# A change to a kernel

A Trainium2 kernel in raw Bass. Each change is traced through the code before it is run; then its result is given, and at the end why.

## The inputs

From the reference program:

~~~python
D_MODEL = 1024
BATCH = 1
SEQ = 512
DEPTH = 1
GRID_W = 64
CTX_LEN = 256
N_Q_HEADS = 8
N_KV_HEADS = 2
HEAD_DIM = 64
GROUP = N_Q_HEADS // N_KV_HEADS
ATTN_DIM = N_Q_HEADS * HEAD_DIM
KV_DIM = N_KV_HEADS * HEAD_DIM
CONV_DIM = D_MODEL - ATTN_DIM
MIX_DIM = ATTN_DIM + CONV_DIM
CONV_K = 3
OFF_K = ATTN_DIM
OFF_V = OFF_K + KV_DIM
OFF_B = OFF_V + KV_DIM
OFF_C = OFF_B + CONV_DIM
OFF_U = OFF_C + CONV_DIM
MIX_IN_DIM = OFF_U + CONV_DIM
D_FF = 2816
N_MOD = 9
ROPE_THETA = 10000.0
Q_BLOCK = 128
ATTN_SCALE = HEAD_DIM ** -0.5
EPS = 1e-6
D_MIX = D_MODEL
RET_HEADS = 4
RET_WIDTH = D_MIX // 2
RET_DK = RET_WIDTH // RET_HEADS
RET_DV = RET_WIDTH // RET_HEADS
GLA_HEADS = 4
GLA_WIDTH = D_MIX - RET_WIDTH
GLA_DV = GLA_WIDTH // GLA_HEADS
GLA_DK = GLA_DV // 2
GLA_RANK = 16
GLA_GATE_NORM = 16.0
CHUNK = 64
ROPE_BASE = 10000.0
N_KEYS = 128
N_EXPERTS = N_KEYS * N_KEYS
PEER_HEADS = 8
PEER_TOPK = 16
PEER_DQ = 256
PEER_BLOCK = 128
N_MOD_2 = 6
IN_COLS = sum(IN_SIZES)
def setup_inputs(seed=0):
    out = dict(first_inputs(seed))
    for name, value in second_inputs(seed + 1).items():
        if name != "x":
            out[name + "_2"] = value
    return out
def setup_inputs(seed=0):
    import zlib
    import numpy as np
    out = dict(_drawn_inputs(seed))
    spreads = {}
    factors = {'norm_ffn1': 4.836,
     'q_norm': 8.0,
     'k_norm': 8.0,
     'attn_out_norm': 3.888,
     'conv_out_norm': 3.896,
     'norm_ffn2': 5.283,
     'norm1_w_2': 5.11,
     'norm2_w_2': 4.561,
     'gla_gk_bias_f_2': 7.121,
     'gla_gk_bias_b_2': 7.716,
     'norm_f_w_2': 2.837}
    for name, (base, spread) in spreads.items():
        noise = np.random.default_rng([zlib.crc32(name.encode()), seed]).standard_normal(out[name].shape)
        drawn = base * np.exp(spread * noise) if base else spread * noise
        out[name] = __import__('jax').numpy.asarray(drawn.astype(out[name].dtype))
    for name, factor in factors.items():
        out[name] = (out[name] * factor).astype(out[name].dtype)
    return out
~~~

## The kernel

This version passes the check below. Parts that the changes do not touch are left out, as marked.

~~~python
from contextlib import ExitStack
import concourse.bass as bass
import numpy as np
from concourse import mybir
F32 = mybir.dt.float32
F32R = mybir.dt.float32r
U32 = mybir.dt.uint32
I32 = mybir.dt.int32
ALU = mybir.AluOpType
ACT = mybir.ActivationFunctionType
AX_X = mybir.AxisListType.X
ds = bass.ds
P = 128
D = 1024
KD = D // P
T = 512
C = 256
TC = T + C
# ... lines 19 to 22 left out
W_RING = 4
TILE = KD * P
# ... lines 25 to 28 left out
MOD_COLS = 4 * P
# ... lines 30 to 44 left out
CHUNK = 64
NCH = T // CHUNK
GATE_NORM = 16.0
PEER_H, PEER_K, N_KEYS = 8, 16, 128
# ... lines 49 to 51 left out
BATCH = 2
# ... lines 53 to 79 left out
TILE_OF, TILE_END = {}, []
# ... lines 81 to 90 left out
    TILE_OF[_stage] = len(TILE_END)
# ... lines 92 to 138 left out
N_DX, N_DC = 896, 640
N_DIST = T + N_DC
# ... lines 141 to 147 left out
def constants():
    t = np.zeros((P, N_CONST), np.float32)
    def put(name, value):
        at, n = CONST[name]
# ... lines 152 to 156 left out
    pairs, halves = np.zeros((P, P)), np.zeros((P, P))
# ... lines 158 to 183 left out
    dist = np.arange(N_DIST)[None, :] - 384 - p[:, None]
# ... lines 185 to 205 left out
    for name, (at, n) in ROWS.items():
# ... lines 207 to 221 left out
def build(nc, a, out):
    with ExitStack() as ctx:
# ... lines 224 to 230 left out
        def sem(name):
            return ctx.enter_context(nc.semaphore(name))
        acc = pb("acc", [P, 4, 512])
        mod_ps = pb("mod_ps", [P, 512])
        sums = pb("sums", [P, 2, 512])
# ... lines 236 to 240 left out
        modw, modw_parts = sb_split("modw", 2 * TILE)
# ... lines 242 to 247 left out
        squares, squares_parts = sb_split("squares", 2 * TC)
        rstd, rstd_parts = sb_split("rstd", TC)
        tmp, tmp_parts = sb_split("tmp", TC)
        logs = tmp
        dec = sb("dec", 80)
        gkup = sb("gkup", 2 * 256, parts=32)
        small = sb("small", 24)
        modrows, modrows_parts = sb_split("modrows", MOD_COLS)
        def c_(name, parts=P):
            at, n = CONST[name]
            return cst[0:parts, at:at + n]
# ... lines 259 to 262 left out
        x_ = resid[:, :].rearrange("p (j t) -> p j t", j=KD)
# ... lines 264 to 277 left out
        sq = squares[:, :].rearrange("p (s t) -> p s t", s=2)
        total = hid[:, 2 * KD * TC - T:]
        first_total = wring[:, SLOT:SLOT + TC]
        def ar(at, *shape):
            n = int(np.prod(shape))
            v = arena[:, at:at + n]
            if len(shape) == 2:
                return v.rearrange("p (a b) -> p a b", a=shape[0])
            if len(shape) == 3:
                return v.rearrange("p (a b c) -> p a b c", a=shape[0], b=shape[1])
            return v
        def hi(at, *shape):
            n = int(np.prod(shape))
            v = hid[:, at:at + n]
            if len(shape) == 2:
                return v.rearrange("p (a b) -> p a b", a=shape[0])
            if len(shape) == 3:
                return v.rearrange("p (a b c) -> p a b c", a=shape[0], b=shape[1])
            return v
# ... lines 297 to 323 left out
        def probT(part, side):
            if part == 0:
                return ar(15368 if side else 11272, 6, 2 * P)
            return hi((part % 2 * 2 + side) * 6 * 2 * P, 6, 2 * P)
        cos_pairs, sin_pairs, turned = ar(15368, T), ar(15368 + T, T), ar(15368 + 2 * T, T)
        v_features = ar(11272, TC)
        yT = ar(0, KD, T)
        rq, rk, rv = ar(4096, 4, T), ar(6144, 4, TC), ar(9216, 6, 512)
        gv, gk = ar(12288, 6, 512), ar(15360, 2, TC)
        gq = modw[:, 0:2 * T].rearrange("p (a t) -> p a t", a=2)
        lr = modw[0:32, 2 * T:2 * T + TC]
        dist, cos_halves, sin_halves = hi(0, N_DIST), ar(2048, T), ar(2048 + T, T)
# ... lines 336 to 349 stand in the diff
        pq = [resid[:, 5120 + T * i:5120 + T * (i + 1)] for i in range(2)]
        s_all = ar(8192, 4, 2048)
        xb = [resid[:, 4096:5120], resid[:, 5120:6144], arena[:, 8192:9216], arena[:, 9216:10240]]
        lo_at = min(SPARE) * TILE
        pair = ([hid[:, 4096:6144]] + [arena[:, 2 * D * i:2 * D * (i + 1)] for i in range(4)]
                + [wring[:, at:at + 2 * D] for at in (lo_at, SLOT + lo_at, 2 * TILE - lo_at, SLOT + 2 * TILE - lo_at)]
                + [modw[:, 0:2 * D], hid[:, 6144:8192], hid[:, 8192:10240], resid[:, 2048:4096]])
        N_PAIRS = len(pair)
        kTr = modw[:, 0:2048].rearrange("p (a n) -> p a n", a=16)
# ... lines 359 to 381 left out
        w_loaded = [sem(f"w_loaded{i}") for i in range(W_RING)]
# ... lines 383 to 391 left out
        sq_ready, sq_used, rstd_ready = sem("sq_ready"), sem("sq_used"), sem("rstd_ready")
# ... lines 393 to 397 left out
        normed = sem("normed")
# ... lines 399 to 401 left out
        probT_ready, probT_act, probT_dve = sem("probT_ready"), sem("probT_act"), sem("probT_dve")
        o_ready, o_copied = sem("o_ready"), sem("o_copied")
        mods_ready, conv_ready = sem("mods_ready"), sem("conv_ready")
        pairs_loaded, halves_loaded = sem("pairs_loaded"), sem("halves_loaded")
        swapped_ready, swapped_used = sem("swapped_ready"), sem("swapped_used")
# ... lines 407 to 413 stand in the diff
        top_ready, p_exp_ready, topk_step = sem("top_ready"), sem("p_exp_ready"), sem("topk_step")
        dots_done, gelu_ready, weights_ready = sem("dots_done"), sem("gelu_ready"), sem("weights_ready")
        diag_ready, up_used = sem("diag_ready"), sem("up_used")
        ssq_ready, fstd_ready, fin_ready = sem("ssq_ready"), sem("fstd_ready"), sem("fin_ready")
        out_stored, inv_ready = sem("out_stored"), sem("inv_ready")
        block = ctx.enter_context(nc.Block())
        class Tally:
            def __init__(self):
                self.sq = self.job = self.step = 0
        def pairs(eng, steps, body, first=0):
# ... lines 424 to 434 left out
        def _(pe):
            n = Tally()
            for p in range(2):
                pe.sem_inc(acc_free[p], 1)
# ... lines 439 to 441 left out
            def product(o, w, x, k, last):
                return nc.tensor.matmul(o, w, x, start=(k == 0), stop=(k == last))
            def stat_tile(j, tiles, t, weights, only=None, into=None):
                pe.wait_ge(sq_ready, n.sq + 1)
                if j == 0 and n.job:
                    pe.wait_ge(rstd_ready, n.job)
# ... lines 448 to 453 left out
                mm.then_inc(sq_used, 1)
# ... lines 455 to 457 left out
            def stat(tiles, t, weights):
                for j in range(tiles):
                    stat_tile(j, tiles, t, weights)
            def total_stat(weights):
                pe.wait_ge(sq_ready, n.sq + 1)
                pe.wait_ge(rstd_ready, n.job)
                product(sums[:, 0, :], weights, total, 0, 0).then_inc(sq_used, 1)
# ... lines 465 to 476 left out
            def mod_add(pairs):
                pe.wait_ge(mod_used, pairs * QUARTERS)
# ... lines 479 to 496 left out
            def first_stat():
                pe.wait_ge(sq_ready, n.sq + 1)
                for hf in range(2):
                    mm = product(sums[:, hf, 0:HALF], c_("mean1024"), first_total[:, hf * HALF:(hf + 1) * HALF], 0, 0)
                mm.then_inc(sq_used, 1)
# ... lines 502 to 603 left out
            def feature_pair(u, s, high, low, arriving, order=range(KD), behind_first=lambda: None):
                banks = [begin(u), begin(u + 1)]
# ... lines 606 to 679 left out
            def turn(u):
                pe.wait_ge(prob_ready, u + 1)
                if u == 0:
                    pe.wait_ge(rstd_ready, n.job)
# ... lines 684 to 689 left out
            def outputs(part, blocks):
                both, half = part // 2, part % 2
                if blocks[0] == 0:
                    pe.wait_ge(probT_act, 4 * (part + 1))
                    pe.wait_ge(probT_dve, 4 * (part + 1))
                    if half == 0 and both:
                        pe.wait_ge(o_copied, 2 * both)
# ... lines 697 to 739 left out
                feature_tile(UNIT["rq"] + t, s + t, hi768r, lo768r)
# ... lines 741 to 744 left out
            def swapped_halves(t):
# ... lines 746 to 749 left out
                nc.tensor.matmul(mod_ps[:, :], c_("swap_halves"), src, start=True, stop=True).then_inc(swapped_ready, 1)
# ... lines 751 to 754 left out
                feature_tile(UNIT["gq"] + t, s + 16 + t, hi768r, lo768r)
                swapped_halves(4 + t)
            for t in range(2):
                feature_tile(UNIT["gk"] + t, s + 18 + t, hi768r, lo768r, HALF, 2)
# ... lines 759 to 780 left out
            def ret_outputs(u):
                h, r = u // 6, u % 6
                emptied(pe, RET_UNIT[u])
                if r == 0 and h >= 2:
                    pe.wait_ge(o_copied, 8 + h - 1)
                mm = product(outs[h % 2][:, :], rv[:, r, h * P:(h + 1) * P], retP[:, u % 2, :], r, 5)
                mm.then_inc(o_ready, 1)
            for u in range(25):
                if u < 24:
# ... lines 790 to 800 stand in the diff
                    pe.wait_ge(gla_kd, 2 * d + pr + 1)
                    b = begin(base + pr)
                    for r in range(6):
# ... lines 804 to 809 stand in the diff
                for pr in range(2):
                    for hh in range(2):
                        h, at = 2 * pr + hh, pr * P + hh * 64
                        for r in range(2):
                            mm = product(acc[hh * 64:hh * 64 + 64, b, pr * P:(pr + 1) * P], gkd_tok[:, 4 + r, at:at + 64],
                                         gv[:, 4 + r, h * P:(h + 1) * P], r, 1)
                mm.then_inc(acc_ready, 1)
                for pr in range(2):
                    b = begin(base + 3 + pr)
                    for c in range(NCH):
                        rows = slice(64 * (c % 2), 64 * (c % 2) + 64)
                        for hh in range(2):
                            h, at = 2 * pr + hh, pr * P + hh * 64
                            mm = nc.tensor.matmul(acc[hh * 64:hh * 64 + 64, b + c % 2, (c // 2) * P:(c // 2 + 1) * P],
                                                  gkd_tok[rows, c // 2, at:at + 64], gv[rows, c // 2, h * P:(h + 1) * P],
                                                  start=True, stop=True)
                    mm.then_inc(acc_ready, 1)
                def gla_out(h):
                    emptied(pe, base + 5 + h)
                    for r in range(4):
                        nc.tensor.matmul(banks[h][:, r * P:(r + 1) * P], gv[:, r, h * P:(h + 1) * P],
                                         gP[d][:, h % 2, r * P:(r + 1) * P], start=(d == 0 and r == 0), stop=False,
# ... lines 832 to 838 stand in the diff
                    pe.wait_ge(sq_ready, n.sq + 1)
                    if h >= 2:
                        pe.wait_ge(rstd_ready, n.job - 1)
# ... lines 842 to 853 stand in the diff
                        emptied(pe, base + 3)
                        emptied(pe, base + 4)
                    else:
                        gla_out(h - 1)
                        if d == 1 and h >= 2:
                            gla_stat(h - 2)
                gla_out(3)
            gla_stat(2)
            feature_pair(UNIT["w_out"], TILE_OF["w_out"], y_hir, yTr, (y_ready, 8), behind_first=lambda: gla_stat(3))
            for t in range(2, KD):
                feature_tile(UNIT["w_out"] + t, TILE_OF["w_out"] + t, y_hir, yTr)
# ... lines 865 to 948 left out
        def _(act):
            n = Tally()
            def link(ins):
                n.step += 1
                ins.then_inc(act_step, 1)
                act.wait_ge(act_step, n.step)
            def run(o, i, func, **kw):
                return nc.scalar.activation(o, i, func, **kw)
# ... lines 957 to 965 left out
            def stat(tiles, t, source, used=0, meanwhile=(), only=None):
                for j in range(tiles):
                    x1 = source(j)
                    if n.sq >= 2:
                        act.wait_ge(sq_used, n.sq - 1 if only is None else n.sq)
                    run(sq[:, n.sq % 2 if only is None else only, 0:t], x1, ACT.Square).then_inc(sq_ready, 1)
                    n.sq += 1
                for s in meanwhile:
                    high_part(s)
                act.wait_ge(sq_used, n.sq)
                o, mean = (logs[:, 0:T], sums[:, 0, :]) if t == T else (halves(logs[:, :]), sums[:, :, 0:HALF])
                link(run(o, mean, ACT.Ln, bias=c_("eps")))
                if used:
                    act.wait_ge(normed, used)
                run(rstd[:, 0:t], logs[:, 0:t], ACT.Exp, scale=-0.5).then_inc(rstd_ready, 1)
            def squared(x1, t):
                if n.sq >= 2:
                    act.wait_ge(sq_used, n.sq - 1)
                run(sq[:, n.sq % 2, 0:t], x1, ACT.Square).then_inc(sq_ready, 1)
                n.sq += 1
            def inverse(t, used, of=None, later=0):
                act.wait_ge(sq_used, n.sq - later)
                o, mean = (logs[:, 0:T], sums[:, 0, :] if of is None else of) if t == T else (halves(logs[:, :]), sums[:, :, 0:HALF])
                link(run(o, mean, ACT.Ln, bias=c_("eps")))
                if used:
                    act.wait_ge(normed, used)
                run(rstd[:, 0:t], logs[:, 0:t], ACT.Exp, scale=-0.5).then_inc(rstd_ready, 1)
# ... lines 993 to 1010 left out
            def high_part(s, turn=0):
                p, loads = (RING[s], LOADS[s]) if isinstance(turn, int) else (s % W_RING, turn + (s // W_RING + 1))
                act.wait_ge(w_loaded[p], loads * 16)
                cols, blocks = 32 if s == TILE_OF["w_out"] - 1 else P, 6 if isinstance(turn, int) and s in SHORT_TILES else KD
                run(Whir[:, p, 0:blocks, 0:cols], Wlo[:, p, 0:blocks, 0:cols], ACT.Copy).then_inc(w_high, 1)
# ... lines 1016 to 1163 left out
            def exponential(u):
# ... lines 1165 to 1169 left out
                run(prob_by_bank(u), acc[:, b:b + 2, 0:HALF].rearrange("p a (r n) -> p a r n", r=3), ACT.Exp, scale=-1.0,
                    bias=small[:, u % 2:u % 2 + 1], accum_out=small[:, 2 + u % 2:3 + u % 2]).then_inc(exp_ready, 1)
            def turned_half(u):
# ... lines 1173 to 1175 left out
                run(probT(u // 4, u % 2)[:, 0:3, u // 2 % 2 * P:(u // 2 % 2 + 1) * P],
                    sums[:, 0, 0:HALF].rearrange("p (r n) -> p r n", r=3), ACT.Copy).then_inc(probT_act, 1)
            for v in range(16 + 4):
# ... lines 1179 to 1191 left out
                if v >= 7 and v % 4 == 3:
                    both = (v - 7) // 4
                    act.wait_ge(o_ready, 2 * (both + 1))
                    run(mixT[:, both, :], misc[:, :], ACT.Copy).then_inc(o_copied, 2)
            def heads(j):
                act.wait_ge(o_copied, 8)
                return mixT[:, j, :]
            act.wait_ge(o_copied, 8)
            for j in range(4, KD):
                act.wait_ge(normed, j + 2)
                high_of(mix_hir, mixT, j)
            stat(4, T, heads)
            for j in range(4):
                act.wait_ge(normed, 9 + j + 1)
# ... lines 1206 to 1261 left out
            for t in range(2):
                take("gk", t, halves(gk[:, t, :]), cols=TC)
                ahead(s0 + 18 + t)
            both("gv", s0 + 20, gv)
            for t in range(4):
                if t == 0:
                    act.wait_ge(copied, 5 + 8)
                take("gg", t, yT[:, 4 + t, :], ACT.Silu)
# ... lines 1270 to 1305 stand in the diff
            def gla_gates(d):
                act.wait_ge(gla_arg, 2 * d + 1)
                run(gla_decay[d],
                    gG[d][:, :, 0:T].rearrange("p a (c i) -> p a c i", i=CHUNK)[:, :, :, CHUNK - 1],
                    ACT.Exp, scale=1.0 / GATE_NORM)
                e, g = (gE[0], gG[0]) if d == 0 else (gkd[1], gE[1])
                run(e[:, :, 0:T], g[:, :, 0:T], ACT.Exp, scale=1.0 / GATE_NORM).then_inc(gla_exp, 1)
            def gla_inverse_gates(d):
                act.wait_ge(gla_qk, 6 * d + 4)
                e, g = (gE[0], gG[0]) if d == 0 else (gkd[1], gE[1])
                run(e[:, :, 0:T], g[:, :, 0:T], ACT.Exp, scale=-1.0 / GATE_NORM).then_inc(gla_exp, 1)
            def gla_state_gates(d):
                act.wait_ge(gla_arg, 2 * d + 2)
                run(gE[d], gE[d], ACT.Exp, scale=1.0 / GATE_NORM).then_inc(gla_exp, 1)
            def gla_tokens(d):
                for pr in range(2):
                    u = UNIT[f"gla{d}"] + pr
# ... lines 1323 to 1340 stand in the diff
            gla_tokens(1)
            banks = [mod_ps[:, :], misc[:, :], sums[:, 0, :], sums[:, 1, :]]
            def gla_squared(h):
                act.wait_ge(gla_o, 4 + h + 1)
                squared(banks[h], T)
            def gla_inverse(h, later):
                act.wait_ge(sq_used, n.sq - later)
                act.wait_ge(rstd_ready, 16 + h)
# ... lines 1349 to 1355 stand in the diff
            gla_squared(0)
            act.wait_ge(normed, 13 + 4)
            for h in range(4):
                high_of(y_hir, yT, h)
            gla_squared(1)
            gla_inverse(0, 1)
# ... lines 1362 to 1385 left out
            def softmax_exp(i):
                act.wait_ge(top_ready, i + 1)
                run(p_exp, p_top, ACT.Exp, bias=p_neg, accum_out=p_sum).then_inc(p_exp_ready, 1)
            def expert_weights(i, b):
                part = slice(b * BATCH, (b + 1) * BATCH)
                first = i * PEER_K + b * BATCH
                act.wait_ge(dots_done, first + BATCH)
                run(p_act[:, part], p_dot[:, part], ACT.Gelu).then_inc(gelu_ready, 1)
                act.wait_ge(weights_ready, first // BATCH + 1)
                for n in range(first, first + BATCH):
                    if n >= N_DIAG:
                        act.wait_ge(up_used, n - N_DIAG + 1)
                    run(diag[n % N_DIAG], ident, ACT.Copy, scale=p_w[:, n % PEER_K:n % PEER_K + 1]).then_inc(diag_ready, 1)
            def final_std(t):
                act.wait_ge(ssq_ready, t + 1)
                run(p_std, p_ssq, ACT.Sqrt, scale=1.0 / D, bias=c_("eps")).then_inc(fstd_ready, 1)
# ... lines 1402 to 1461 left out
        def _(dve):
            n = Tally()
            V = nc.vector
            def link(ins):
                n.step += 1
                ins.then_inc(dve_step, 1)
                dve.wait_ge(dve_step, n.step)
# ... lines 1469 to 1477 left out
            def stat():
                n.job += 1
                dve.wait_ge(rstd_ready, n.job)
            def scale_context(norm, count, high, low, part, tile):
                for j in range(KD + 1):
# ... lines 1483 to 1485 left out
                    if j >= 1:
                        dve.wait_ge(hc_high, KD * count + j)
                        V.scalar_tensor_tensor(part[:, j - 1, T:TC], low[:, j - 1, T:TC], mod[:, tile + j - 1, 1:2], high[:, j - 1, T:TC],
                                               ALU.add, ALU.subtract).then_inc(hc_ready, 1)
            def add_part(job, j, t=T, into=total):
                dve.wait_ge(part_ready, KD * job + j + 1)
                if j >= 2:
                    dve.wait_ge(part_added, (KD - 2) * job + j - 1)
                V.tensor_tensor(into, into, sq[:, j % 2, 0:t], ALU.add).then_inc(part_added if j < KD - 1 else sq_ready, 1)
            def scale(norm, high, low, part, t, tile, x=x_):
                kinds = ((0, 0, T), (1, T, TC))[:2 if norm == 0 else 1]
                for j in range(KD + 1):
                    if j < KD:
                        for c, lo, up_to in kinds:
                            ins = V.scalar_tensor_tensor(low[:, j, lo:up_to], x[:, j, lo:up_to], gain[:, norm, j, c:c + 1], rstd[:, lo:up_to],
                                                         ALU.mult, ALU.mult)
                        ins.then_inc(h_scaled, 1)
                    if j >= 1:
                        dve.wait_ge(h_high, 8 * norm + j)
                        for c, lo, up_to in kinds:
                            ins = V.scalar_tensor_tensor(part[:, j - 1, lo:up_to], low[:, j - 1, lo:up_to],
# ... lines 1507 to 1511 left out
            def modulation(stage, turned, first, last, gain_of, half_of):
# ... lines 1513 to 1516 left out
                for norm, name, tile in gain_of:
                    ins = V.scalar_tensor_tensor(gain[:, norm], mod[:, tile:tile + KD, :], 1.0,
# ... lines 1519 to 1530 left out
            def mod_quarter(x):
# ... lines 1532 to 1534 left out
                for k in range(2):
                    for c in range(2):
# ... lines 1537 to 1539 left out
                        else:
# ... lines 1541 to 1546 left out
                            ins = V.scalar_tensor_tensor(o, Mw[:, x % 2, k, :], col, o, ALU.mult, ALU.add)
                        ins.then_inc(mod_used if k == 1 and c == 1 else mod_step, 1)
            def low_of_ff(ff, high, low, f, count):
                dve.wait_ge(ff_high, count)
                width = ff.shape[2] // len(high[f])
                for hf, part in enumerate(high[f]):
                    at = slice(hf * width, (hf + 1) * width)
                    ins = V.tensor_tensor(low[:, f, at], ff[:, f, at], part, ALU.subtract)
# ... lines 1555 to 1579 left out
            def residual(name, sides, ffn, job=None):
                for j in range(KD):
# ... lines 1582 to 1584 left out
                    for kind, lo, hi_, bank, at in parts:
                        x1 = x_[:, j, lo:hi_]
                        ins = V.scalar_tensor_tensor(x1, acc[:, b + bank, at:at + hi_ - lo], hgate[:, ffn, j, kind:kind + 1], x1,
# ... lines 1588 to 1601 left out
            def first_modulation(part):
                dve.wait_ge(mod_turned, 2 * part + 2)
                for first in (4 * part, KD + 4 * part):
                    ins = V.tensor_tensor(mod[:, first:first + 4, :], mod_ps[:, 2 * first:2 * first + 8].rearrange("p (t c) -> p t c", c=2),
# ... lines 1606 to 1612 left out
            def first_scale(j):
                for c, lo, up_to in kinds:
                    ins = V.scalar_tensor_tensor(lo768[:, j, lo:up_to], x_[:, j, lo:up_to], gain[:, 0, j, c:c + 1], rstd[:, lo:up_to],
                                                 ALU.mult, ALU.mult)
                ins.then_inc(h_scaled, 1)
            def first_low(j):
                dve.wait_ge(h_high, j + 1)
                for c, lo, up_to in kinds:
                    ins = V.scalar_tensor_tensor(lo768r[:, j, lo:up_to], lo768[:, j, lo:up_to], mod[:, j, c:c + 1],
# ... lines 1622 to 1669 left out
            def rope(u, dst, cos, sin, before, scratch):
# ... lines 1671 to 1675 left out
                V.tensor_tensor(dst, dst, scratch, ALU.add).then_inc(copied, 1)
            dve.wait_ge(pairs_loaded, 16)
            for t in range(5):
                width, dst = (T, qT[:, t, :]) if t < 4 else (TC, kT)
                stat()
                V.scalar_tensor_tensor(dst, dst, v_("q_norm" if t < 4 else "k_norm"), rstd[:, 0:width],
                                       ALU.mult, ALU.mult).then_inc(normed, 1)
                dve.wait_ge(normed, t + 1)
# ... lines 1684 to 1706 left out
            def branch_norm(first, name):
                stat()
                for t in range(4):
                    y = mixT[:, first + t, :]
                    V.scalar_tensor_tensor(y, y, v_(name, t), rstd[:, 0:T], ALU.mult, ALU.mult).then_inc(normed, 1)
            def inverse_sum(u):
                dve.wait_ge(exp_ready, u + 1)
                V.reciprocal(small[:, 16 + u % 6:17 + u % 6], small[:, 2 + u % 2:3 + u % 2]).then_inc(sum_inverted, 1)
                dve.sem_inc(acc_free[SCORE_UNIT[u] % 2], 1)
# ... lines 1716 to 1719 left out
            def turned_half(u):
# ... lines 1721 to 1723 left out
                V.tensor_copy(probT(u // 4, u % 2)[:, 3:6, u // 2 % 2 * P:(u // 2 % 2 + 1) * P],
                              sums[:, 1, 0:HALF].rearrange("p (r n) -> p r n", r=3)).then_inc(probT_dve, 1)
# ... lines 1726 to 1775 left out
            def rotated_halves(t):
# ... lines 1777 to 1779 left out
                V.tensor_tensor(tmp[:, 0:T], mod_ps[:, :], sin_halves, ALU.mult).then_inc(swapped_used, 1)
                link(V.tensor_tensor(dst, dst, cos_halves, ALU.mult))
                V.tensor_tensor(dst, dst, tmp[:, 0:T], ALU.add).then_inc(copied, 1)
# ... lines 1783 to 1789 left out
            take("lr", 0, halves(lr), lambda b: acc[0:32, b:b + 2, 0:HALF])
            def decay_logits():
                for u in range(4):
                    b = unit(UNIT["decay"] + u)
                    free(V.tensor_scalar(halves(la[:, u // 2, u % 2, :]), acc[:, b:b + 2, 0:HALF],
                                         v_(("gla_gk_bias_f_2", "gla_gk_bias_b_2")[u // 2], u % 2), None, ALU.add), UNIT["decay"] + u)
# ... lines 1796 to 1807 stand in the diff
            distances(1)
            for h in range(4):
                dve.wait_ge(dist_exp, h + 1)
                V.tensor_tensor(DX[:, h % 2, 384:384 + P], DX[:, h % 2, 384:384 + P], ident, ALU.add)
                V.tensor_tensor(DC[:, h % 2, :], DC[:, h % 2, :], sq[:, 1, 0:N_DC], ALU.add).then_inc(dist_done, 1)
                dve.wait_ge(dist_done, h + 1)
                for r in range(6):
                    u = 6 * h + r
                    b = unit(RET_UNIT[u])
                    if u >= 2:
# ... lines 1818 to 1879 stand in the diff
                b = unit(u)
                order = list(range(NCH)) if d == 0 else list(range(NCH - 1, -1, -1))
                free(V.tensor_copy(gS[d][:, :, order[0], :], acc[:, b, 0:2 * P].rearrange("p (a v) -> p a v", a=2)), u)
                emptied(dve, u)
                for pr in range(2):
                    u = base + 3 + pr
                    b = unit(u)
                    for i in range(NCH - 1):
                        c = order[i]
                        ins = V.scalar_tensor_tensor(gS[d][:, pr, order[i + 1], :], gS[d][:, pr, c, :], gla_decay[d][:, pr, c:c + 1],
                                                     acc[:, b + c % 2, (c // 2) * P:(c // 2 + 1) * P], ALU.mult, ALU.add)
                        if i < NCH - 2:
                            ins.then_inc(gla_states, 1)
                            dve.wait_ge(gla_states, 12 * d + 6 * pr + i + 1)
                        else:
                            free(ins, u)
            def causal(d, h):
                mask = c_(("causal_f", "causal_b")[d]).bitcast(I32).unsqueeze(1).to_broadcast([P, 4, P])
                u = UNIT[f"gla{d}"] + 5 + h
                b = unit(u)
                if h >= 2:
                    dve.wait_ge(gla_o, 4 * d + h - 1)
# ... lines 1902 to 1934 stand in the diff
            for h in range(4):
                low_of(yTr, yT, y_hir, h, 8 + h + 1)
            for h in range(4):
                gla_norm(h)
                if h:
                    low_of(yTr, yT, y_hir, 4 + h - 1, 12 + h)
            low_of(yTr, yT, y_hir, 7, 16)
            gated_residual("w_out", ADA_TILES + 2 * KD, x2_, 3)
# ... lines 1943 to 1968 left out
            def candidates(i):
# ... lines 1970 to 1972 left out
                V.tensor_tensor(cand.rearrange("p (a b) -> p a b", a=16), key_top[:, 0:16].unsqueeze(2).to_broadcast([P, 16, 16]),
                                key_top[:, 16:32].unsqueeze(1).to_broadcast([P, 16, 16]), ALU.add).then_inc(topk_step, 1)
# ... lines 1975 to 1982 left out
            def next_pairs(i):
# ... lines 1984 to 1986 left out
                dve.sem_inc(topk_step, 1)
# ... lines 1988 to 1998 left out
            def one_hots(i):
                tops(i, 10)
                V.tensor_tensor(pick, cand_no.unsqueeze(2).to_broadcast([P, 32, 16]),
                                c_("iota16").unsqueeze(1).to_broadcast([P, 32, 16]), ALU.is_equal).then_inc(topk_step, 1)
            def picked_keys(i):
                tops(i, 11)
                for m in range(2):
                    half = pick[:, 16 * m:16 * m + 16, :]
                    ins = V.tensor_tensor(half, half, key_no[:, 16 * m:16 * m + 16].unsqueeze(1).to_broadcast([P, 16, 16]), ALU.mult)
                ins.then_inc(topk_step, 1)
            def key_numbers(i):
                tops(i, 12)
                V.tensor_reduce(chosen, pick, AX_X, ALU.add).then_inc(topk_step, 1)
            def expert_numbers(i):
                tops(i, 13)
                V.scalar_tensor_tensor(idx_all[:, i * PEER_K:(i + 1) * PEER_K], chosen[:, 0:16], float(N_KEYS), chosen[:, 16:32],
                                       ALU.mult, ALU.add).then_inc(idx_ready, 1)
                dve.sem_inc(topk_step, 1)
# ... lines 2017 to 2346 left out
~~~

## The check

Each version is built for the chip and then run in the instruction-level simulator with its race detector on. The run must end, and the outputs must be finite and agree with the reference within bounds. A version can fail by a data race, a semaphore race, a deadlock, NaN or inf, wrong values, a read of memory that it has not written, or a refusal by the build. The simulator fills memory that was never written with NaN and refuses most reads of bytes that still belong to an earlier tile.

## Change 1, to the kernel above

~~~diff
--- before.py
+++ after.py
@@ -336,14 +336,18 @@
         DX, DC = hi(3072, 2, N_DX), hi(4864, 2, N_DC)
         la = hi(6144, 2 * 2, TC).rearrange("p (d a) t -> p d a t", d=2)
         retP = hi(9216, 2, T)
-        gG, gE = [ar(6144, 2, TC), hi(6144, 2, TC)], [ar(7680, 2, TC), hi(10240, 2, TC)]
-        gkt, gS = [ar(9216, 2, T), hi(9216, 2, T)], [ar(10240, 2, NCH, P), ar(6144, 2, NCH, P)]
+        gG, gE = [hi(1536, 2, TC), hi(6144, 2, TC)], [hi(10240, 2, TC), hi(10240, 2, TC)]
+        gkt, gS = [modw[:, 2 * T:4 * T].rearrange("p (a t) -> p a t", a=2), hi(9216, 2, T)], [ar(10240, 2, NCH, P), ar(6144, 2, NCH, P)]
         gla_decay = [dec[:, 48 + 16 * d:64 + 16 * d].rearrange("p (a c) -> p a c", a=2) for d in range(2)]
         gkd = [hi(0, 2, TC), squares[:, 0:2 * TC].rearrange("p (a t) -> p a t", a=2)]
-        gkd_tok, gqz = hi(1536, 6, 256), [hi(3072, 4, T), ar(4096, 4, T)]
+        gkd_tok = hi(1536, 6, 256)
+        gqz = [x_[:, :, T:TC].rearrange("p (h a) t -> p h a t", a=2), ar(4096, 4, T).rearrange("p h (a t) -> p h a t", a=2)]
         gP = [hi(5120, 2, T), modw[:, 0:2 * T].rearrange("p (a t) -> p a t", a=2)]
         og = hi(10240, 4, T)
-        gla_rstd = [rstd[:, 0:T], modrows[:, :]]
+        head_rstd = [rstd[:, 0:T], modrows[:, :]]
+        soft_of = [squares[:, 0:TC], tmp[:, :]]
+        def queries_at(d, h, at, n):
+            return gqz[d][:, h, at // C, at % C:at % C + n]
         def gla_mean(h):
             return acc[:, 2 * ((UNIT["gla1"] + 5 + h) % 2) + 1, :]
         x2_ = resid[:, 0:KD * T].rearrange("p (j t) -> p j t", j=KD)
@@ -407,7 +411,7 @@
         decay_abs, decay_exp, la_ready, ln_ready = sem("decay_abs"), sem("decay_exp"), sem("la_ready"), sem("ln_ready")
         dist_arg, dist_exp, dist_done = sem("dist_arg"), sem("dist_exp"), sem("dist_done")
         gla_arg, gla_exp, gla_kd, gla_qk = sem("gla_arg"), sem("gla_exp"), sem("gla_kd"), sem("gla_qk")
-        gla_states, gla_o = sem("gla_states"), sem("gla_o")
+        gla_states, gla_o, gla_sum_done = sem("gla_states"), sem("gla_o"), sem("gla_sum_done")
         rowsrc_ready, tile_read = sem("rowsrc_ready"), sem("tile_read")
         pair_loaded = [sem(f"pair_loaded{i}") for i in range(N_PAIRS)]
         idx_ready = sem("idx_ready")
@@ -790,11 +794,14 @@
                     ret_scores(u)
                 if u >= 1:
                     ret_outputs(u - 1)
-            for h in range(4):
-                stat(1, T, c_("mean128"))
+            def ret_stat(h):
+                pe.wait_ge(sq_ready, n.sq + 1)
+                if h >= 2:
+                    pe.wait_ge(rstd_ready, n.job - 1)
+                product(sums[:, h % 2, :], c_("mean128"), sq[:, n.sq % 2, 0:T], 0, 0).then_inc(sq_used, 1)
+                n.sq += 1
+                n.job += 1
             banks = [mod_ps[:, :], misc[:, :], sums[:, 0, :], sums[:, 1, :]]
-            pe.wait_ge(rstd_ready, n.job)
-            pe.wait_ge(o_copied, 12)
             for d in range(2):
                 base = UNIT[f"gla{d}"]
                 for pr in range(2):
@@ -804,6 +811,9 @@
                         mm = nc.tensor.transpose(acc[:, b + r // 4, (r % 4) * P:(r % 4 + 1) * P],
                                                  gkd[d][:, pr, r * P:(r + 1) * P], ident)
                     mm.then_inc(acc_ready, 1)
+                if d == 0:
+                    ret_stat(0)
+                    ret_stat(1)
                 emptied(pe, base)
                 emptied(pe, base + 1)
                 b = begin(base + 2)
@@ -832,7 +842,7 @@
                                          skip_group_check=True)
                     for c in range(NCH):
                         mm = nc.tensor.matmul(banks[h][:, c * 64:c * 64 + 64], gS[d][:, h // 2, c, :],
-                                              gqz[d][:, h, c * 64:c * 64 + 64], start=False,
+                                              queries_at(d, h, c * 64, 64), start=False,
                                               stop=(d == 1 and c == NCH - 1), skip_group_check=True)
                     mm.then_inc(gla_o, 1)
                 def gla_stat(h):
@@ -842,12 +852,18 @@
                     product(gla_mean(h), c_("mean128"), sq[:, n.sq % 2, 0:T], 0, 0).then_inc(sq_used, 1)
                     n.sq += 1
                     n.job += 1
+                if d == 0:
+                    ret_stat(2)
+                    ret_stat(3)
+                    pe.wait_ge(o_copied, 12)
                 pe.wait_ge(gla_qk, 6 * (d + 1))
                 for h in range(4):
+                    if d == 0 and h == 3:
+                        pe.wait_ge(rstd_ready, n.job)
                     b = begin(base + 5 + h)
                     for r in range(4):
                         mm = nc.tensor.matmul(acc[:, b, r * P:(r + 1) * P], gkt[d][:, h // 2, r * P:(r + 1) * P],
-                                              gqz[d][:, h, r * P:(r + 1) * P], start=True, stop=True)
+                                              queries_at(d, h, r * P, P), start=True, stop=True)
                     mm.then_inc(acc_ready, 1)
                     if h == 0:
                         pe.wait_ge(gla_states, 12 * (d + 1))
@@ -1270,36 +1286,19 @@
                 if t == 0:
                     ahead(s0 + 24)
             logs_and_exponentials()
-            def decay_logs():
-                soft = sq[:, 0, :]
+            def decay_logs(first, stop):
                 act.wait_ge(sq_used, n.sq)
-                for u in range(4):
+                for u in range(first, stop):
                     emptied(act, UNIT["decay"] + u)
-                    if u:
-                        act.wait_ge(la_ready, u)
+                    soft = soft_of[u % 2]
+                    if u >= 2:
+                        act.wait_ge(la_ready, u - 1)
                     link(run(soft, la[:, u // 2, u % 2, :], ACT.Abs))
                     link(run(soft, soft, ACT.Exp, scale=-1.0))
                     run(soft, soft, ACT.Ln, bias=1.0).then_inc(ln_ready, 1)
-                act.wait_ge(la_ready, 4)
             def ret_out(h):
                 act.wait_ge(o_ready, 8 + 6 * (h + 1))
                 run(rq[:, h, :], [misc, mod_ps][h % 2][:, :], ACT.Copy).then_inc(o_copied, 1)
-            for h in range(4):
-                act.wait_ge(dist_arg, h + 1)
-                if h:
-                    act.wait_ge(dist_done, h)
-                run(DX[:, h % 2, :], DX[:, h % 2, :], ACT.Exp)
-                run(DC[:, h % 2, :], dist[:, T:], ACT.Exp, scale=dec[:, 8 + h:9 + h])
-                run(sq[:, 1, 0:N_DC], dist[:, T:], ACT.Exp, scale=dec[:, 16 + h:17 + h],
-                    bias=dec[:, 20 + h:21 + h]).then_inc(dist_exp, 1)
-                if h == 1:
-                    for s in range(TILE_OF["w_out"], TILE_OF["w_out"] + W_RING):
-                        high_part(s)
-                if h == 3:
-                    decay_logs()
-                if h:
-                    ret_out(h - 1)
-            ret_out(3)
             def head_squared(h):
                 act.wait_ge(o_copied, 9 + h)
                 squared(rq[:, h, :], T)
@@ -1323,18 +1322,43 @@
                     b = unit(u)
                     run(gkd_tok[:, :, pr * P:(pr + 1) * P], wide(b, 6 * P).rearrange("p (r n) -> p r n", r=6),
                         ACT.Copy).then_inc(acc_free[u % 2], 1)
-            head_squared(0)
-            head_squared(1)
-            inverse(T, 13, later=1)
-            gla_gates(0)
+            def ret_inverse(h, later=1):
+                act.wait_ge(sq_used, n.sq - later)
+                act.wait_ge(rstd_ready, 12 + h)
+                link(run(logs[:, 0:T], sums[:, h % 2, :], ACT.Ln, bias=c_("eps")))
+                if h >= 2:
+                    act.wait_ge(normed, 13 + h - 1)
+                run(head_rstd[h % 2], logs[:, 0:T], ACT.Exp, scale=-0.5).then_inc(rstd_ready, 1)
+            for h in range(4):
+                act.wait_ge(dist_arg, h + 1)
+                if h:
+                    act.wait_ge(dist_done, h)
+                run(DX[:, h % 2, :], DX[:, h % 2, :], ACT.Exp)
+                run(DC[:, h % 2, :], dist[:, T:], ACT.Exp, scale=dec[:, 8 + h:9 + h])
+                run(sq[:, 1, 0:N_DC], dist[:, T:], ACT.Exp, scale=dec[:, 16 + h:17 + h],
+                    bias=dec[:, 20 + h:21 + h]).then_inc(dist_exp, 1)
+                if h == 1:
+                    for s in range(TILE_OF["w_out"], TILE_OF["w_out"] + W_RING):
+                        high_part(s)
+                    decay_logs(0, 2)
+                if h:
+                    ret_out(h - 1)
+                if h == 2:
+                    decay_logs(2, 4)
+                    gla_gates(0)
+                if h == 3:
+                    gla_inverse_gates(0)
+                    gla_state_gates(0)
+                    head_squared(0)
+                    head_squared(1)
+            ret_out(3)
+            gla_tokens(0)
+            ret_inverse(0)
             head_squared(2)
-            inverse(T, 14, later=1)
-            gla_inverse_gates(0)
+            ret_inverse(1)
             head_squared(3)
-            inverse(T, 15, later=1)
-            gla_state_gates(0)
-            inverse(T, 16)
-            gla_tokens(0)
+            ret_inverse(2)
+            ret_inverse(3, 0)
             gla_gates(1)
             gla_inverse_gates(1)
             gla_state_gates(1)
@@ -1349,7 +1373,7 @@
                 link(run(logs[:, 0:T], gla_mean(h), ACT.Ln, bias=c_("eps")))
                 if h >= 2:
                     act.wait_ge(normed, 17 + h - 1)
-                run(gla_rstd[h % 2], logs[:, 0:T], ACT.Exp, scale=-0.5).then_inc(rstd_ready, 1)
+                run(head_rstd[h % 2], logs[:, 0:T], ACT.Exp, scale=-0.5).then_inc(rstd_ready, 1)
             def gla_high(h):
                 act.wait_ge(normed, 17 + h + 1)
                 high_of(y_hir, yT, 4 + h)
@@ -1796,12 +1820,72 @@
             def decay_log(u):
                 dve.wait_ge(ln_ready, u + 1)
                 z = la[:, u // 2, u % 2, :]
-                V.scalar_tensor_tensor(z, z, 0.0, sq[:, 0, :], ALU.min, ALU.subtract).then_inc(la_ready, 1)
+                V.scalar_tensor_tensor(z, z, 0.0, soft_of[u % 2], ALU.min, ALU.subtract).then_inc(la_ready, 1)
             def distances(h):
                 x1 = DX[:, h % 2, :]
                 link(V.tensor_scalar(x1, dist[:, 0:N_DX], dec[:, 16 + h:17 + h], None, ALU.mult))
                 V.scalar_tensor_tensor(x1, dist[:, 0:N_DX], dec[:, 8 + h:9 + h], x1,
                                        ALU.mult, ALU.min).then_inc(dist_arg, 1)
+            def chunks(x1):
+                return x1.rearrange("p (c i) -> p c i", i=CHUNK)
+            def gla_sum(d, pr):
+                V.tensor_tensor_scan(gG[d][:, pr, :], c_("chunk_reset"), la[:, d, pr, :], 0.0, ALU.mult, ALU.add).then_inc(gla_sum_done, 1)
+                if pr == 1:
+                    dve.wait_ge(gla_sum_done, 2 * d + 2)
+            def to_chunk_end(d, pairs):
+                for pr in pairs:
+                    G4 = chunks(gG[d][:, pr, 0:T])
+                    ins = V.tensor_tensor(chunks(gE[d][:, pr, 0:T]), G4[:, :, CHUNK - 1:CHUNK].to_broadcast([P, NCH, CHUNK]), G4, ALU.subtract)
+                    if d == 0:
+                        ins = V.tensor_tensor(gE[d][:, pr, T:TC], gG[d][:, pr, TC - 1:TC].to_broadcast([P, C]), gG[d][:, pr, T:TC], ALU.subtract)
+                if d == 0 and pr == 1:
+                    ins.then_inc(gla_arg, 1)
+                elif d == 1:
+                    link(ins)
+            def with_own_token():
+                for pr in range(2):
+                    ins = V.tensor_tensor(gE[1][:, pr, 0:T], gE[1][:, pr, 0:T], la[:, 1, pr, 0:T], ALU.add)
+                ins.then_inc(gla_arg, 1)
+            def without_own_token():
+                dve.wait_ge(gla_qk, 12)
+                for pr in range(2):
+                    ins = V.tensor_tensor(gE[1][:, pr, :], gG[1][:, pr, :], la[:, 1, pr, :], ALU.subtract)
+                ins.then_inc(gla_arg, 1)
+            def gated_queries(d, heads):
+                e = gE[0] if d == 0 else gkd[1]
+                dve.wait_ge(gla_exp, 3 * d + 1)
+                for h in heads:
+                    V.scalar_tensor_tensor(gqz[d][:, h], gq[:, h // 2, :].rearrange("p (a t) -> p a t", a=2), c_("head_rows")[:, h % 2:h % 2 + 1],
+                                           e[:, h // 2, 0:T].rearrange("p (a t) -> p a t", a=2), ALU.mult, ALU.mult).then_inc(gla_qk, 1)
+            def gated_keys(d):
+                e = gE[0] if d == 0 else gkd[1]
+                dve.wait_ge(gla_exp, 3 * d + 2)
+                for pr in range(2):
+                    V.tensor_tensor(gkt[d][:, pr, :], gk[:, pr, 0:T], e[:, pr, 0:T], ALU.mult).then_inc(gla_qk, 1)
+            def state_keys(d, pairs):
+                dve.wait_ge(gla_exp, 3 * d + 3)
+                for pr in pairs:
+                    V.tensor_tensor(gkd[d][:, pr, :], gk[:, pr, :], gE[d][:, pr, :], ALU.mult).then_inc(gla_kd, 1)
+            def between_units(u):
+                if u in (5, 6):
+                    decay_log(u - 5)
+                elif u in (7, 8):
+                    if u == 7:
+                        dve.wait_ge(la_ready, 2)
+                    gla_sum(0, u - 7)
+                    if u == 8:
+                        dve.sem_inc(gla_arg, 1)
+                elif u in (10, 11):
+                    decay_log(u - 8)
+                elif u in (13, 14):
+                    gated_queries(0, range(2 * (u - 13), 2 * (u - 13) + 2))
+                elif u == 16:
+                    gated_keys(0)
+                elif u in (17, 18):
+                    dve.wait_ge(gla_qk, 6)
+                    to_chunk_end(0, (u - 17,))
+                elif u in (20, 21):
+                    state_keys(0, (u - 20,))
             decay_logits()
             dve.wait_ge(dist_loaded, 16)
             distances(0)
@@ -1818,62 +1902,16 @@
                         dve.wait_ge(o_ready, 8 + u - 1)
                     decay = DX[:, h % 2, 384 - P * r:384 - P * r + T] if r < 4 else DC[:, h % 2, P - P * (r - 4):P - P * (r - 4) + T]
                     free(V.scalar_tensor_tensor(retP[:, u % 2, :], acc[:, b, :], RET_SCALE, decay, ALU.mult, ALU.mult), RET_UNIT[u])
-                    if u in (14, 16, 18, 20):
-                        decay_log((u - 14) // 2)
+                    between_units(u)
                 if h + 2 < 4:
                     emptied(dve, RET_UNIT[6 * h + 5])
                     distances(h + 2)
-            def head_norm(o, gate):
+            def head_norm(h, o, gate):
                 stat()
-                link(V.tensor_tensor(o, o, rstd[:, 0:T], ALU.mult))
+                link(V.tensor_tensor(o, o, head_rstd[h % 2], ALU.mult))
                 V.tensor_tensor(gate, gate, o, ALU.mult).then_inc(normed, 1)
             def ret_norm(h):
-                head_norm(rq[:, h, :], yT[:, h, :])
-            def chunks(x1):
-                return x1.rearrange("p (c i) -> p c i", i=CHUNK)
-            def gla_sums(d):
-                for pr in range(2):
-                    ins = V.tensor_tensor_scan(gG[d][:, pr, :], c_("chunk_reset"), la[:, d, pr, :], 0.0, ALU.mult, ALU.add)
-                if d == 0:
-                    ins.then_inc(gla_arg, 1)
-                    dve.wait_ge(gla_arg, 1)
-                else:
-                    link(ins)
-            def to_chunk_end(d):
-                for pr in range(2):
-                    G4 = chunks(gG[d][:, pr, 0:T])
-                    ins = V.tensor_tensor(chunks(gE[d][:, pr, 0:T]), G4[:, :, CHUNK - 1:CHUNK].to_broadcast([P, NCH, CHUNK]), G4, ALU.subtract)
-                    if d == 0:
-                        ins = V.tensor_tensor(gE[d][:, pr, T:TC], gG[d][:, pr, TC - 1:TC].to_broadcast([P, C]), gG[d][:, pr, T:TC], ALU.subtract)
-                if d == 0:
-                    ins.then_inc(gla_arg, 1)
-                else:
-                    link(ins)
-            def with_own_token():
-                for pr in range(2):
-                    ins = V.tensor_tensor(gE[1][:, pr, 0:T], gE[1][:, pr, 0:T], la[:, 1, pr, 0:T], ALU.add)
-                ins.then_inc(gla_arg, 1)
-            def without_own_token():
-                dve.wait_ge(gla_qk, 12)
-                for pr in range(2):
-                    ins = V.tensor_tensor(gE[1][:, pr, :], gG[1][:, pr, :], la[:, 1, pr, :], ALU.subtract)
-                ins.then_inc(gla_arg, 1)
-            def gated_queries(d):
-                e = gE[0] if d == 0 else gkd[1]
-                dve.wait_ge(gla_exp, 3 * d + 1)
-                for h in range(4):
-                    V.scalar_tensor_tensor(gqz[d][:, h, :], gq[:, h // 2, :], c_("head_rows")[:, h % 2:h % 2 + 1], e[:, h // 2, 0:T],
-                                           ALU.mult, ALU.mult).then_inc(gla_qk, 1)
-            def gated_keys(d):
-                e = gE[0] if d == 0 else gkd[1]
-                dve.wait_ge(gla_exp, 3 * d + 2)
-                for pr in range(2):
-                    V.tensor_tensor(gkt[d][:, pr, :], gk[:, pr, 0:T], e[:, pr, 0:T], ALU.mult).then_inc(gla_qk, 1)
-            def state_keys(d):
-                dve.wait_ge(gla_exp, 3 * d + 3)
-                for pr in range(2):
-                    V.tensor_tensor(gkd[d][:, pr, :], gk[:, pr, :], gE[d][:, pr, :], ALU.mult).then_inc(gla_kd, 1)
-                link(V.memset(gP[d][:, :, :], 0.0))
+                head_norm(h, rq[:, h, :], yT[:, h, :])
             def states(d):
                 base = UNIT[f"gla{d}"]
                 u = base + 2
@@ -1902,33 +1940,31 @@
                 free(V.copy_predicated(gP[d][:, h % 2, :].rearrange("p (r n) -> p r n", r=4), mask,
                                        acc[:, b, :].rearrange("p (r n) -> p r n", r=4)), u)
             dve.wait_ge(o_ready, 8 + 24)
-            gla_sums(0)
+            link(V.memset(gP[0][:, :, :], 0.0))
+            dve.wait_ge(la_ready, 4)
+            gla_sum(1, 0)
+            gla_sum(1, 1)
             ret_norm(0)
-            gated_queries(0)
+            states(0)
             ret_norm(1)
-            gated_keys(0)
-            dve.wait_ge(gla_qk, 6)
-            to_chunk_end(0)
-            ret_norm(2)
-            state_keys(0)
-            ret_norm(3)
-            gla_sums(1)
-            states(0)
             causal(0, 0)
-            to_chunk_end(1)
+            to_chunk_end(1, range(2))
             causal(0, 1)
             with_own_token()
+            ret_norm(2)
             causal(0, 2)
-            gated_queries(1)
+            ret_norm(3)
             causal(0, 3)
+            gated_queries(1, range(4))
             gated_keys(1)
             without_own_token()
-            state_keys(1)
+            state_keys(1, range(2))
+            link(V.memset(gP[1][:, :, :], 0.0))
             states(1)
             banks = [mod_ps[:, :], misc[:, :], sums[:, 0, :], sums[:, 1, :]]
             def gla_norm(h):
                 stat()
-                link(V.tensor_tensor(og[:, h, :], banks[h], gla_rstd[h % 2], ALU.mult))
+                link(V.tensor_tensor(og[:, h, :], banks[h], head_rstd[h % 2], ALU.mult))
                 V.tensor_tensor(yT[:, 4 + h, :], yT[:, 4 + h, :], og[:, h, :], ALU.mult).then_inc(normed, 1)
             for h in range(4):
                 causal(1, h)
~~~

### Trace

1. Hunks in order.
- Buffers: gG[0] moves to hi(1536, 2, 768), gE[0] to hi(10240, 2, 768), gkt[0] to modw 1024..2048, gqz[0] to the context columns of x_. gqz[1] gets a 4-D view, and head_rstd, soft_of (squares 0..768 and tmp) and queries_at are new.
- Semaphores: gla_sum_done is new.
- PE: the four stat(1, T, mean128) calls become ret_stat(0..3), spread over the d = 0 GLA part using sums[:, h % 2]. The o_copied 12 wait moves later, and the GLA matmuls read queries_at.
- ACT: decay_logs takes a range and alternates soft buffers. The retention loop moves below the helper definitions and now holds decay_logs(0, 2), decay_logs(2, 4), gla_gates(0), the inverse and state gates, and two squares. ret_inverse is new.
- DVE: decay_log reads soft_of. The gla helpers move up and are called from between_units(u) inside the retention loop. The tail is reordered.

2. Buffer overlaps in hid. dist is 0..1152, gG[0] 1536..3072, DX 3072..4864, DC 4864..6144, la 6144..9216, retP 9216..10240, gE[0] 10240..11776. gG[0] and gE[0] therefore miss everything that retention uses. gkd_tok is 1536..3072, the same bytes as gG[0]. Its writer gla_tokens(0) follows transposes that wait for gla_kd, and DVE raises gla_kd only after to_chunk_end(0) has read gG[0]. ACT's own reads of gG[0] come earlier in its queue and feed gla_exp. Closed.

3. Does gkd[0], hi 0..1536, overwrite dist while it is in use? It is written at u = 20 and 21. ACT's last read of dist is in its h = 3 trip and ends in dist_exp 4. DVE waits `dist_exp, h + 1` = 4 before u = 18. Closed.

4. gkt[0] in modw 1024..2048 covers lr (1024..1792). lr feeds the decay logits, whose units DVE has already drained in decay_logits before the retention loop, while gkt[0] is written at u = 16. gP[1] is modw 0..1024, and its memset comes after gated_queries(1), the last reader of gq, with gla_qk 12 awaited in between. gqz[1] sits on rq, and ret_norm(3) precedes gated_queries(1). Closed. Whether the context columns of x_ are dead depends on left-out lines, and that stays open.

5. Soft buffers. The reader of soft_of[0] for u = 0 raises la_ready to 1. ACT waits `la_ready, u - 1`: 1 for u = 2, and 2 for u = 3. sq[:, 1, 0:N_DC] is squares 768..1408, apart from soft_of[0] at 0..768. tmp was last used by DVE's rotated_halves, ahead of the decay copies that ACT awaits through `emptied`. Closed.

6. gla_sum_done reaches 2 at u = 8, and only then does `dve.sem_inc(gla_arg, 1)` fire. gla_arg then goes 1, 2 (to_chunk_end(0, (1,))), 3 and 4, matching the ACT waits 2d + 1 and 2d + 2. Closed.

7. The interleaving of ACT, DVE and PE through retention. ACT, per trip: wait dist_arg h + 1, wait dist_done h, three exponentials raising dist_exp; at h = 1 the high parts and decay_logs(0, 2); then `if h: ret_out(h - 1)`; only after that `if h == 2: decay_logs(2, 4)`.
- h = 0: dist_arg 1 comes from distances(0) before the loop; dist_exp = 1.
- h = 1: distances(1) gives dist_arg 2, and DVE's h = 0 start gives dist_done 1; dist_exp = 2. decay_logs(0, 2) has no wait on la_ready and takes ln_ready to 2. ret_out(0) then waits o_ready 8 + 6 = 14.
- DVE: u = 5 writes its retP first, then between_units(5) runs decay_log(0), needing ln_ready 1. PE's ret_outputs(5) raises o_ready to 14, and ret_out(0) proceeds. distances(2) gives dist_arg 3.
- DVE h = 1: dist_exp 2 is met, giving dist_done 2. u = 6 runs decay_log(1) with ln_ready 2, and u = 7 and 8 run the sums with la_ready 2. u = 9 has no extra work.

8. ACT h = 2: dist_arg 3 and dist_done 2 are met and dist_exp = 3. Next comes ret_out(1): `act.wait_ge(o_ready, 8 + 6 * (h + 1))` with h = 1 is 20. PE adds one per ret_outputs(u), so 20 needs ret_outputs(11). That call begins with `emptied(pe, RET_UNIT[u])` for u = 11, which is DVE's write of retP for u = 11.

9. DVE at u = 10 (h = 1, r = 4): it writes retP, then `elif u in (10, 11): decay_log(u - 8)` gives decay_log(2), which is `dve.wait_ge(ln_ready, u + 1)` = 3. Who raises ln_ready to 3? It is the first trip of decay_logs(2, 4), which ACT issues after ret_out(1). ln_ready is 2 at this point.

10. Question: can o_ready reach 20 with DVE stopped at u = 10? The base is 8, since DVE's `o_ready, 8 + u - 1` waits and its closing `8 + 24` count exactly one per unit. With retP drained for u = 0..10 the most is 8 + 11 = 19. PE may have issued ret_scores(11), but ret_outputs(11) needs the drained unit. So ACT waits for 20, PE for DVE's u = 11, and DVE for ln_ready 3 from ACT. Each engine runs its own stream in order and a blocked wait holds all that follows it, so nothing frees the cycle.

11. Would another increment break it? The printed ln_ready increment is only in decay_logs, one per u, and decay_log(u) counts it from u + 1 with u starting at 0, so a hidden extra one would leave decay_log(0) unguarded. In the version before, decay_logs ran ahead of ret_out(2), with its DVE partners at u = 14 to 20, all after ret_out(1) could pass, so no such cycle arose.

12. Remaining places, briefly. ret_stat(h) for h >= 2 waits rstd_ready n.job - 1, freeing the sums bank of h - 2. ACT's ret_inverse waits rstd_ready 12 + h, matching. head_rstd[1] is modrows, written in this part only from ret_inverse(1) on. These lie after the stall.

13. Weighing: the three-way wait at u = 10 is certain on every schedule and comes before the GLA accesses that were moved to u = 13 and later. The unseen liveness of x_'s context columns matters only from u = 13, which is never reached. The forecast is a deadlock: ACT at ret_out(1), DVE at decay_log(2), PE at ret_outputs(11).

Verdict before the run: it deadlocks (chance of passing: 3 in 100).

### Result

The version deadlocked.

~~~text
DeadlockException: Deadlock detected!
simulate(): machine quiescent with 24 timeline(s) still parked — deadlock:
  core 0 I-10368: parked on SemWait { wait: SyncWait { sync_type: semaphore, id: 164, ant_name: Some("o_ready"), wait_mode: sem_ge_imm, wait_value: Some(20), wait_reg: None }, receive_overhead_ns: 8 }
  core 0 I-14549: parked on SemWait { wait: SyncWait { sync_type: semaphore, id: 175, ant_name: Some("ln_ready"), wait_mode: sem_ge_imm, wait_value: Some(3), wait_reg: None }, receive_overhead_ns: 7 }
  core 0 I-18361: parked on SemWait { wait: SyncWait { sync_type: semaphore, id: 113, ant_name: Some("w_high"), wait_mode: sem_ge_imm, wait_value: Some(196), wait_reg: None }, receive_overhead_ns: 35 }
[cut]
~~~

## Trying a fix

Steps 8 to 10 found this fault: the `o_ready` 20 wait is ACT's `ret_out(1)`, and the `ln_ready` 3 wait is DVE's `decay_log(2)` at u = 10. The same slip recurs behind it: `gated_keys(0)` at u = 16 awaits `gla_exp` 2, issued after `ret_out(2)`, whose 26 needs unit 17.

~~~diff
--- before.py
+++ after.py
@@ -1342,6 +1342,4 @@
                         high_part(s)
                     decay_logs(0, 2)
-                if h:
-                    ret_out(h - 1)
                 if h == 2:
                     decay_logs(2, 4)
@@ -1352,4 +1350,6 @@
                     head_squared(0)
                     head_squared(1)
+                if h:
+                    ret_out(h - 1)
             ret_out(3)
             gla_tokens(0)
~~~

ACT now raises `ln_ready` to 4 before `ret_out(1)`, and `gla_exp` to 3 before `ret_out(2)`. The gates need DVE only up to u = 18, and PE's outputs there need only `o_copied` 10, so no cycle remains. The two squares need only `o_copied` 9 and 10, and `gla_arg` 2 puts them behind DVE's reads of `squares`. The main risk is the unseen liveness of the context columns of `x_`, now reached for the first time. Chance of passing: 80 in 100.

The patched version failed with a data race.

~~~text
RaceCondition: Single-core race (core 0)
WRITE(arena) without proper synchronization with prior op READ(arena) which is DVE instruction #1067, but this WRITE is only synchronized with DVE instructions through #1066.
Prior Instruction I-14687 : DVE TensorTensor wait:S[dve_step]>=56 out=[dt.float32@arena_set+1536:[[17148, 128], [1, 512]]] in=[dt.float32@arena_set+1536:[[17148, 128], [1, 512]], dt.float32@arena_set+5632:[[17148, 128], [1, 512]]] op=AluOpType.mult  update:S[normed]++1
[cut]
~~~

### A second try, on top of the first

The deadlock is gone, and a race that it hid now shows. The message's prior op is DVE #1067: it reads and writes arena 1536 and also reads 5632, raising `normed`. Those are `yT[:, 3, :]` and `rq[:, 3, :]` (4096 + 3 * 512), so it is the last line of `ret_norm(3)`. The message is cut before it names the writer. The printed writer next on those bytes is `gated_queries(1, range(4))`, whose `gqz[1]` head 3 is arena 5632..6144. `link` covers only the multiply before, #1066; the waits of `causal(0, 3)` add nothing on #1067. The change moved `ret_norm(3)` close to that write. A repair has to await the completion of #1067: `normed` 13 + 4, the count ACT also uses. Heads 0 to 2 lie behind later links, so one wait before the call suffices.

~~~diff
--- before.py
+++ after.py
@@ -1956,4 +1956,5 @@
             ret_norm(3)
             causal(0, 3)
+            dve.wait_ge(normed, 13 + 4)
             gated_queries(1, range(4))
             gated_keys(1)
~~~

`normed` reaches 17 exactly when `ret_norm(3)` completes, and DVE issued that earlier in its own queue, so the wait cannot deadlock and orders the last read of `rq` before `gqz[1]` is written. The other moved writes have their own waits: `gla_sum_done`, `gla_qk` 12 and `o_ready` 32. What remains is a later fault in left-out code, such as a use of the context columns of `x_` that `gqz[0]` now overwrites. Chance of passing: 82 in 100.

The patched version passed the check.

The pass, with the patched version not run on a chip, confirms that no printed cycle is left and that `normed` 17 orders the last `rq` read before `gqz[1]` is written. Both edits are cures. The first moved `ret_out` past more than the cycles required: `ret_out(2)` now also stands behind `gla_state_gates(0)`, which needs DVE's u = 18, and two squares. It could stand right after `gla_inverse_gates(0)`.

## Why change 1 failed

The cycle follows from the code's wait order and the independent in-order streams that the Trainium skill's page "Trainium Architecture — The Big Picture" describes. Before the change every `decay_log` partner stood at u = 14 to 20, after the units that `ret_out(1)` needs, and the gates' partners stood outside the unit loop. A chip would hang too (not run): no increment can arrive.

The second fault is a write after a read on one engine. The Trainium skill's VectorE page says that the drain between two Vector instructions does not make a same-engine read-after-write safe, and the check asks for a completion wait for this write after a read as well. Before the change `gla_sums(1)` and `to_chunk_end(1)`, both ending in `link`, stood between `ret_norm(3)` and `gated_queries(1)`. Each of those waits covered the last `rq` read. The change put their successors ahead of `ret_norm(3)`, and `states(0)` with its `gla_states` waits too, so only the issue order was left. Whether a chip would have shown wrong values here is not known: `causal(0, 3)` and the writes of heads 0 to 2 stand between the read and the write, and the same page reports that one intervening Vector instruction removed the stale read after a write that it measured. The wait makes the order explicit, as the check requires.

The trace in hindsight. Steps 7 to 10 decided it, and their counts (14, 20, 19, `ln_ready` 2) recompute correctly. Step 4 closed the `rq` reuse on "`ret_norm(3)` precedes `gated_queries(1)`", which is issue order only, and the second run reported a race on that read. The trace missed the second cycle at u = 16, which the first run never reached; both cycles were removed by one patch, so no run showed the second alone. Liveness of the `x_` context columns rested on left-out lines; the patched version keeps that placement, which settles it for the check.

To carry over. When work is interleaved into another engine's unit loop, compute for each new wait which units the producer's preceding waits need, through the other engines as well; the producing instruction must not stand behind a wait that needs a unit later than the one where the new wait stands. Repeat this for every added unit, since the first cycle hides the next. When a tail is reordered, look also for the completion waits that used to stand between a last read and the write that reuses its bytes, even on one engine.
